# A change to a kernel

A Trainium2 kernel in raw Bass. Each change is traced through the code before it is run; then its result is given, and at the end why.

## The inputs

From the reference program:

~~~python
D_MODEL = 1024
BATCH = 1
SEQ = 256
DEPTH = 2
PLE_DIM = 256
R_HEADS = 4
R_DK = 64
R_DV = 128
R_CHUNK = 128
ROPE_BASE = 10000.0
M_HEADS = 4
M_DK = 64
M_DV = 128
M_CHUNK = 64
M_CONV = 4
AB_MIX = R_HEADS * R_DV + M_HEADS * M_DV
AB_SIZES = (R_HEADS * R_DK, R_HEADS * R_DK, R_HEADS * R_DV, R_HEADS * R_DV,
            M_HEADS * M_DK, M_HEADS * M_DK, M_HEADS * M_DV, M_HEADS * M_DV,
            M_HEADS, M_HEADS)
AB_COLS = sum(AB_SIZES)
N_HEADS = 16
N_KV_GROUPS = 2
HEAD_DIM = 64
CMP_BLOCK = 32
CMP_STRIDE = 16
CMP_HIDDEN = 256
SLC_BLOCK = 64
N_SELECT = 16
WINDOW = 512
Q_BLOCK = 128
NSA_SIZES = (N_HEADS * HEAD_DIM,) + (N_KV_GROUPS * HEAD_DIM,) * 6 + (N_HEADS * 3,)
NSA_COLS = sum(NSA_SIZES)
D_FF = 2816
FFN_CONV = 3
NEG = -1e30
BIG = 1e30
EPS = 1e-6
GRID_W = 64
CTX_LEN = 256
N_EVEN = (DEPTH + 1) // 2
N_ODD = DEPTH // 2
FOURIER_GROUPS = 4
FOURIER_GROUP_DIM = 128
FOURIER_WIDTH = FOURIER_GROUPS * FOURIER_GROUP_DIM
CONV_GROUPS = 4
CONV_WIDTH = 512
def setup_inputs(seed=0):
    out = dict(first_inputs(seed))
    for name, value in second_inputs(seed + 1).items():
        if name != "x":
            out[name + "_2"] = value
    return out
def setup_inputs(seed=0):
    import zlib
    import numpy as np
    out = dict(_drawn_inputs(seed))
    spreads = {}
    factors = {'ab_conv_b': 4.736,
     'ab_ret_norm_g': 5.344,
     'ab_ig_b': 8.0,
     'ab_m_norm_g': 5.768,
     'nsa_norm_g': 7.436,
     'nsa_q_norm_g': 8.0,
     'nsa_k_norm_g': 8.0,
     'nsa_cmp_pos_k': 8.0,
     'nsa_gate_b': 6.603,
     'ffn_norm_g': 2.882,
     'ffn_conv_b': 4.158,
     'ple_norm_g': 4.304,
     'ple_gate_norm_g': 8.0,
     'ctx_2': 13.323,
     'b_mod_2': 5.339,
     'norm_mix_g_2': 7.407,
     'norm_ffn_g_2': 36.559,
     'q_norm_g_2': 64.0,
     'k_norm_g_2': 64.0,
     'sink_logit_2': 8.0,
     'b_router_g_2': 57.612,
     'b_router_e_2': 64.0,
     'nsa_cmp_pos_v': 5.985,
     'c_ctx_2': 2.701}
    for name, (base, spread) in spreads.items():
        noise = np.random.default_rng([zlib.crc32(name.encode()), seed]).standard_normal(out[name].shape)
        drawn = base * np.exp(spread * noise) if base else spread * noise
        out[name] = __import__('jax').numpy.asarray(drawn.astype(out[name].dtype))
    for name, factor in factors.items():
        out[name] = (out[name] * factor).astype(out[name].dtype)
    return out
~~~

## The kernel

This version passes the check below. Parts that the changes do not touch are left out, as marked.

~~~python
from contextlib import ExitStack
import numpy as np
import concourse.bass as bass
from concourse import mybir
F32 = mybir.dt.float32
I32 = mybir.dt.int32
U32 = mybir.dt.uint32
ALU = mybir.AluOpType
ACT = mybir.ActivationFunctionType
AXX = mybir.AxisListType.X
P = 128
D = 1024
T = 256
KC = D // P
# ... lines 15 to 18 left out
NC_CMP = (T - 32) // 16 + 1
NE = 32
FE = 512
CAP = 64
# ... lines 23 to 28 stand in the diff
        a = np.asarray(a, np.float64)
        full = np.zeros((P, a.shape[1]))
        full[:a.shape[0]] = a
        entries.append((name, full))
# ... lines 33 to 73 left out
    add("iota", np.broadcast_to(np.arange(P), (P, P)))
# ... lines 75 to 77 left out
    add("token", i[:, None] + P * np.arange(4)[None, :] - NO_TOKEN)
    late = ("ident", "eps", "ones", "up_to", "iota", "number_in_slot", "token", "axcos0", "axsin0", "band0", "axcos1", "axsin1", "band1")
# ... lines 80 to 98 left out
def param_table(x):
# ... lines 100 to 114 left out
    items += [(f"b_mod{i}{v}", pk(x["b_mod_2"][i, D * v:D * v + D])) for i in range(2) for v in range(6)]
# ... lines 116 to 131 left out
    def step(self, instr, *keys):
        instr.then_inc(self.sem, 1)
        self.n += 1
        for k in keys:
            assert (self.name, k) not in self.table or self.table[self.name, k] == self.n, k
            self.table[self.name, k] = self.n
        return instr
    def settle(self):
        self.eng.wait_ge(self.sem, self.n)
def build_program(nc, a, out, table, PARAM_AT, stop=None):
    ctx = ExitStack()
    with ctx:
# ... lines 144 to 147 left out
        X = sb("resid", 4 * D)[:, :].rearrange("p (t d) -> p t d", t=4)
        HTF = sb("normed_t", KC * 512)[:, :]
        HT = HTF.rearrange("p (k t) -> p k t", k=KC)
        XS = sb("scaled", 2 * D)[:, :].rearrange("p (t d) -> p t d", t=2)
        ring = sb("ring", RING * 4096)
        CST = sb("consts", CONST_AT["decay0"][0] + 7760)
        Z = sb("arena", 12288)
        GB = sb("rows_bcast", 2 * D)[:, :].rearrange("p (t d) -> p t d", t=2)
# ... lines 156 to 159 left out
        PS = ctx.enter_context(nc.psum_tensor("psum", [P, 8, 512], F32))
        slots = [ring[:, i * 4096:(i + 1) * 4096] for i in range(RING)]
        sems = {n: sem(f"{n}_done") for n in ("pe", "act", "dve", "pool")}
# ... lines 163 to 168 left out
        def cst(name, rows=P):
            o, n = CONST_AT[name]
            return CST[0:rows, o:o + n]
        ident = cst("ident")
        def upto(who, key):
            return table.get((who, key), 1)
# ... lines 175 to 187 left out
        on = lambda st: stop is None or order.index(st) <= order.index(stop)
# ... lines 189 to 205 left out
        def mod_tile(i, m_):
            w = a["w_mod_2"][i].rearrange("(p k) n -> p k n", k=KC)
            wtile(f"mod{i}.{m_}", (lambda s: s.rearrange("p (k n) -> p k n", k=4),
                                   w[:, 4 * (m_ % 2):4 * (m_ % 2) + 4, D * (m_ // 2):D * (m_ // 2) + D]))
        def ffn_tiles(i):
# ... lines 211 to 220 left out
            for d in range(6):
                nk = min(4, FC - 4 * d)
                wtile(f"ffn{i}.down{d}",
                      (lambda s, nk=nk: s[:, 0:nk * D].rearrange("p (c n) -> p c n", n=D),
# ... lines 225 to 278 left out
            for i in range(2):
                if moe_at[i] == n + 1:
                    before_moe[i] = list(last)
        def W(name):
# ... lines 283 to 288 stand in the diff
        rows_written = [sem(f"mod_rows{i}_written") for i in range(2)]
        modc_loaded = [sem(f"mod_columns{i}_loaded") for i in range(2)]
        gates_written = [sem(f"gate_rows{i}_written") for i in range(2)]
        gate_loaded = [sem(f"gate{j}_loaded") for j in range(4)]
# ... lines 293 to 337 left out
        def norm_table(ac, p):
            p.step(ac.activation(SM[0:1, 824:825], cst("eps", 1), ACT.Sqrt))
        def norm_act_tile(ac, p, name, t):
            p.step(ac.activation(XS[:, t % 2, :], X[:, t, :], ACT.Square, accum_out=SM[:, 800 + t:801 + t]))
            p.settle()
            p.step(ac.activation(SM[:, 804 + t:805 + t], SM[:, 800 + t:801 + t], ACT.Sqrt, bias=cst("eps"), scale=1.0 / D), f"{name}.rs{t}")
# ... lines 344 to 351 left out
        def norm_scale(dv, p, name, t):
# ... lines 353 to 355 left out
            p.step(dv.tensor_scalar(XS[:, t % 2, :], X[:, t, :], SM[:, 808 + t:809 + t], None, ALU.mult), f"{name}.xs{t}")
        def norm_dve(dv, p, name, tiles, g, shift=None, scaled=()):
# ... lines 358 to 362 left out
        def norm_columns(dv, p, name, tiles, g, shift=None):
            for t in tiles:
                for hf in range(1 if (name, t) in SHARED else 2):
                    dv.wait_ge(sems["pe"], upto("pe", f"{name}.tr{t}{hf}"))
                    if shift is not None:
# ... lines 368 to 373 left out
                        continue
# ... lines 375 to 410 left out
        def ab_pe(te):
# ... lines 412 to 474 left out
            def ml_scores(h):
# ... lines 476 to 479 left out
                p.step(pe.matmul(PS[:, 1, 0:256], cst(f"head{h}", 4), G4, start=True, stop=True), f"ml.gb{h}")
# ... lines 481 to 534 left out
        def ab_act(ac, p):
# ... lines 536 to 557 left out
            p.step(ac.activation(gates4[:, 256:512], gates4[:, 256:512], ACT.Ln, bias=cst("ones", 4)[:, 0:1]), "ab.ln")
# ... lines 559 to 603 left out
        def head_norm_sums(dv, p, tag):
            for t in range(2):
                dv.wait_ge(sems["act"], upto("act", f"{tag}.sq{t}"))
                p.step(dv.tensor_reduce(SR2[:, t, 0:4], h4(RTMP[:, 2 * t:2 * t + 2, :].rearrange("p a b -> p (a b)")), AXX, ALU.add))
# ... lines 608 to 617 left out
        def ab_dve(dv, p):
            norm_dve(dv, p, "n.ab", (0, 1), lambda t: g_ab)
            dv.wait_ge(consts_loaded, 16)
            for t in range(2):
# ... lines 622 to 624 left out
                cs = cst(f"cos{t}").unsqueeze(1).to_broadcast([P, 8, 32])
                sn = cst(f"sin{t}").unsqueeze(1).to_broadcast([P, 8, 32])
# ... lines 627 to 652 left out
            p.step(dv.tensor_tensor_scan(LN, cst("ones", 4), lf, 0.0, ALU.mult, ALU.add))
# ... lines 654 to 659 left out
            def ret_decay(h):
                dv.wait_ge(sems["pe"], upto("pe", f"ret.s{h}"))
                p.step(dv.tensor_tensor(PB[:, h, :], PS[:, h % 2, 0:384], cst(f"decay{h}"), ALU.mult), f"ret.p{h}")
# ... lines 663 to 678 left out
            def ml_causal(h):
# ... lines 680 to 682 left out
                p.step(dv.tensor_tensor(PB[:, h, :], PS[:, 0, 0:384], cst("causal_mul"), ALU.mult), f"ml.ps{h}")
# ... lines 684 to 732 left out
            for t in range(2):
                for n in range(2):
# ... lines 735 to 737 left out
                    xr = X[:, t, 512 * n:512 * n + 512]
# ... lines 739 to 762 left out
        def mod_sum(te, i, v):
            te.eng.wait_ge(sems["dve"], upto("dve", f"mod{i}.{2 * v + 1}.used"))
            te.take(3, "dve", f"mod{i}.row{v}")
            for r in range(2):
                for h in range(2):
                    g = 32 * (2 * r + h)
                    m = te.eng.matmul(PS[g:g + 32, 3, :], cst("ones")[:, 0:32], MACC[:, v % 2, r, 512 * h:512 * h + 512], start=True, stop=True)
# ... lines 770 to 775 left out
        def mod_row_act(ac, i, v):
            ac.wait_ge(sems["dve"], upto("dve", f"mod{i}.row{v}"))
            for r in range(2):
                ac.dma_start(mod_dram[i, r, D * v:D * v + D].rearrange("(h n) -> h n", h=2), MROW[64 * r:64 * r + 64:32, :])\
                    .then_inc(rows_written[i], 16)
        def mod_columns_pool(po, i):
            po.wait_ge(rows_written[i], 32 * 6)
            for r in range(2):
                po.dma_start(MODC[:, i, r], mod_dram[i, r].rearrange("(v p k) -> p v k", v=6, p=P)).then_inc(modc_loaded[i], 16)
            po.wait_ge(sems["dve"], upto("dve", f"mod{i}.col"))
            for v in (2, 5):
                for r in range(2):
                    po.dma_start(mod_dram[i, r, D * v:D * v + D].rearrange("(p k) -> p k", p=P), MODC[:, i, r, v, :])\
# ... lines 789 to 803 left out
        DOWN_V = GB[:, 0, 0:512]
# ... lines 805 to 821 left out
        def ffn_pe(te, i):
# ... lines 823 to 834 left out
            def taken(which, reader):
                te.take(DOWN_BANK[which], *reader)
            def down(d):
                te.weights(f"ffn{i}.down{d}")
                for j in (2 * d, 2 * d + 1):
                    first = j % 2 == 0
                    pe.wait_ge(sems["dve"], upto("dve", f"ffn{i}.g{2 * j + 1}"))
                    if j == 0:
                        taken(1, ("act", f"ffn{i}.v"))
                        taken(2, ("dve", f"ffn{i}.x11"))
# ... lines 845 to 849 left out
                    if j == 0:
                        taken(7, ("dve", f"ffn{i}.x21"))
                        taken(5, ("dve", f"ffn{i}.x22"))
# ... lines 853 to 856 left out
                    if j == 0:
                        taken(6, ("dve", f"ffn{i}.u2"))
                        taken(4, ("dve", f"ffn{i}.res11"))
                    product(6, (j,))
                    product(4, (j,))
                    if j == 0:
                        taken(3, ("dve", f"ffn{i}.res10"))
# ... lines 864 to 1135 left out
        NST = Z[:, 11862:12102]
# ... lines 1137 to 1401 left out
        def nsa_dve(dv, p):
# ... lines 1403 to 1509 left out
            st = [NST[:, 100 + 32 * t:116 + 32 * t] for t in range(2)]
# ... lines 1511 to 1552 left out
            for w in range(n + 2):
                for u in range(2):
                    if w < n:
# ... lines 1556 to 1560 left out
                        for a_ in range(2):
                            o, q = L * a_, 16 * (w // 4) + 8 * a_ + 2 * (w % 4) + u
                            p.step(dv.tensor_tensor_reduce(NB[w % 3][:, u, o:o + L], PS[:, 2 * (w % 2) + u, o:o + L],
                                                           cst("causal_add")[:, P * (1 - t):256], -1.0, 3e38, ALU.add, ALU.min, NMX[:, q:q + 1]),
# ... lines 1565 to 1594 left out
            for t in range(2):
                for n in range(2):
# ... lines 1597 to 1599 left out
                    xr = X[:, t, 512 * n:512 * n + 512]
# ... lines 1601 to 1614 left out
        ET2 = {"a": quarter(Z[:, 5120:6144]), "c": quarter(GB[:, 0, :]), "h": quarter(Z[:, 8192:9216]), "b": quarter(GB[:, 0, :])}
        ET3 = {"a": quarter(Z[:, 6144:7168]), "c": quarter(GB[:, 1, :]), "h": quarter(Z[:, 9216:10240]), "b": quarter(GB[:, 1, :])}
# ... lines 1617 to 1633 left out
        def em_pe(te):
# ... lines 1635 to 1698 left out
            for n in range(9):
                if n < 8:
                    s_, g = n // 4, n % 4
                    te.take(4 + n % 2, "act", f"em.fx{n}")
                    for t2 in range(2):
                        m = pe.matmul(PS[:, 4 + n % 2, 0:256], EA[:, 2 * s_ + t2, P * g:P * g + P], cst(f"dft{t2}"), start=t2 == 0, stop=t2 == 1)
                    p.step(m, f"em.f{n}")
                if n >= 1:
# ... lines 1707 to 1711 left out
                    pe.matmul(PS[:, 6 + v % 2, 0:256], cst("dft_cos"), EFX[:, v % 2, 0:256], start=True, stop=False)
                    p.step(pe.matmul(PS[:, 6 + v % 2, 0:256], cst("dft_nsin"), EFX[:, v % 2, 256:512], start=False, stop=True), f"em.g{v}")
# ... lines 1714 to 1771 left out
        def residual(dv, p, tag, who, src, t, n, gate, key, buf):
            xr = X[:, t, 512 * n:512 * n + 512]
# ... lines 1774 to 1776 left out
        def em_dve(dv, p):
# ... lines 1778 to 1892 left out
            def plain(q):
                dv.wait_ge(sems["pe"], upto("pe", f"em.o2{q}"))
                residual(dv, p, "em", "pe", PS[:, OUT_BANK[1][q], :], q, 0, GB[:, 0, :], f"em.res0{q}", RES[:, q, :])
# ... lines 1896 to 1899 left out
            def block_out(which, q, part, t, n, key):
                summed(which, q, part, RES[:, q, :], key)
                p.settle()
                residual(dv, p, "em", "pe", RES[:, q, :], t, n, GB[:, t // 2, :], f"em.res{n}{t}", RES[:, q, :])
# ... lines 1904 to 2062 left out
        def at_dve(dv, p):
# ... lines 2064 to 2068 left out
            def head_norm(key, src, ng, o, g, free):
                dv.wait_ge(sems["act"], upto("act", key + ".sq"))
                s = WST[:, o:o + ng]
                p.step(dv.tensor_reduce(s, WSQ[:, 0:64 * ng].rearrange("p (h e) -> p h e", h=ng), AXX, ALU.add))
# ... lines 2073 to 2083 left out
            def rotate(t, ng, dsts, key):
                x = WN[:, 0:64 * ng].rearrange("p (h a s e) -> p h a s e", h=ng, a=2, s=2)
                b = lambda c: cst(c).rearrange("p (a e) -> p a e", a=2).unsqueeze(1).to_broadcast([P, ng, 2, 16])
# ... lines 2087 to 2121 left out
            for w in range(n + 2):
                for u in range(2):
                    if w < n:
# ... lines 2125 to 2129 left out
                        p.step(dv.tensor_tensor_reduce(WB[w % 3][:, u, :], PS[:, 2 * (w % 2) + u, :], cst(f"band{t}"), -1.0, WNS[:, h:h + 1],
# ... lines 2131 to 2159 left out
            for t in range(2):
                for n in range(2):
# ... lines 2162 to 2164 left out
                    residual(dv, p, "at", "pe", PS[:, 4 + 2 * t + n, :], t, n, GB[:, 0, :], f"at.res{n}{t}", RES[:, t % 2, :])
# ... lines 2166 to 2172 left out
        DEAD = CST[:, CONST_AT["decay0"][0]:][:, 0:7760]
        ROUTER = PRM[:, 0:288].rearrange("p (k n) -> p k n", k=8)
        TOKEN_IN = DEAD[:, 7680:7744].rearrange("p (c t) -> p c t", c=PAIRS)
        SLOT_GATE = DEAD[:, 7744:7760]
# ... lines 2177 to 2183 left out
        class Experts:
            def __init__(self, layer, nt, following):
                self.l, self.nt, self.following = layer, nt, following
                self.lanes = 2 if nt == 4 else 4
                self.cap, self.groups = P // self.lanes, NE // self.lanes
                self.tiles = 3 * NE
                self.over_row = cst("iota") if nt == 4 else DEAD[:, 3456:3456 + CAP]
# ... lines 2191 to 2194 left out
                self.xm_written = s("inputs_written")
# ... lines 2196 to 2199 left out
                self.free = "yx" if nt == 2 else "yc"
                self.unit_bank = [(5, 0, 1)[i % 3] for i in range(2 * nt)]
                self.selected = s("over_selection_steps")
                self.picked, self.xa = s("over_rows_picked"), s("over_rows_copied")
                self.t1, self.m1, self.t2, self.m2 = s("over_rows_turned"), s("over_hidden_ready"), s("over_hidden_turned"), s("over_block_ready")
                self.xt, self.sl, self.y = s("over_rows_t_copied"), s("over_silu_done"), s("over_block_copied")
                self.h, self.g = s("over_hidden_copied"), s("over_gated_done")
# ... lines 2207 to 2212 stand in the diff
                own = [slots[slot_of[n]] for n in self.owners]
                mid, top = Z[:, 4096:8192], Z[:, 8192:12288]
                rest = DEAD[:, 2944:3584]
                if nt == 4:
                    self.homes = ["free", "own0", "own1", "own2", "own4", "own3", "top", "mid", "normed"]
                    self.slots = [DEAD[:, 3584:7680], own[0], own[1], own[2], own[4], own[3], top, mid, HTF]
                    self.YW = [DEAD[:, 0:1024], DEAD[:, 1024:2048]]
                    self.turned, self.hidden_t, self.pick_at = DEAD[:, 2048:3072], XSF[:, 0:512], DEAD[:, 3072:3584]
                else:
                    at_tables = CST[:, CONST_AT["axcos0"][0]:][:, 0:4096]
                    self.homes = ["free", "own0", "own1", "own2", "mid", "top", "tables", "own3", "own4", "parts", "normed"]
                    parts = [X[:, 2:4, :].rearrange("p t d -> p (t d)"), GB[:, 1, :], Z[:, 2048:3072]]
                    self.slots = [DEAD[:, 3584:7680], own[0], own[1], own[2], mid, top, at_tables, own[3], own[4], parts, HTF]
                    self.YW = [XSF[:, 0:1024], XSF[:, 272:400]]
# ... lines 2227 to 2233 left out
                self.PICK = self.pick_at.rearrange("p (t n) -> p t n", t=nt)
# ... lines 2235 to 2245 left out
                self.OHW = self.YW[1][:, 0:64 * nt].rearrange("p (t k e) -> p t k e", t=nt, k=2)
                self.FIRST = R[:, 560:560 + self.lanes * nt].rearrange("p (t h) -> p t h", t=nt)
                self.SEL = XSF[:, 1280:1280 + P * nt].rearrange("p (t h r) -> p t h r", t=nt, h=self.lanes)
                self.TM = SM[:, 256:256 + 64 * nt].rearrange("p (t k e) -> p t k e", t=nt, k=2)
# ... lines 2250 to 2252 left out
                self.HR = (self.YW[0] if nt == 4 else rest)[:, 0:2 * self.cap * nt].rearrange("p (t k r) -> p t k r", t=nt, k=2)
# ... lines 2254 to 2258 left out
                self.rk, self.qq, self.st, self.sl_, self.ov = [q(i, 2 * nt).rearrange("p (t k) -> p t k", t=nt) for i in range(7, 12)]
# ... lines 2260 to 2279 left out
            def load_weights(self, sp, n):
# ... lines 2281 to 2284 left out
                elif home == "free":
                    if self.l:
                        sp.wait_ge(sems["pe"], upto("pe", moe[0].done_with(moe[0].last_in(0))))
                elif home in ("tables", "parts"):
                    sp.wait_ge(sems["dve"], upto("dve", "at.y3"))
                elif home == "normed":
                    sp.wait_ge(sems["pe"], upto("pe", f"{self.L}.xmt{self.nt - 1}1"))
                elif home == "mid":
                    sp.wait_ge(sems["dve"], upto("dve", "em.res03" if self.nt == 4 else "at.y3"))
                elif home == "top" and self.nt == 4:
                    sp.wait_ge(sems["pe"], upto("pe", "em.out0.used"))
                elif home == "top":
# ... lines 2297 to 2323 left out
            def sp(self, sp, tiles):
# ... lines 2325 to 2333 left out
                with sp.If(n > 0):
                    sp.dma_start(self.OXM[:, 0:self.nt, :], xm_dram[0:P * self.nt, :].rearrange("(t p) d -> p t d", p=P)).then_inc(self.o_rows, 16)
                    with sp.Fori(0, n) as j:
                        sp.wait_ge(self.y, j + 1)
                        e = sp.value_load(OVF[0:1, bass.ds(j, 1)], min_val=0, max_val=NE - 1)
                        for k in range(3):
                            src = self.w[k][bass.ds(e, 1)].rearrange("a (p k) n -> p (a k n)", p=P)
# ... lines 2341 to 2345 left out
                    load_tile(sp, name, parts)
            def pe_turn(self, te, c):
                pe, p, L, b = te.eng, te.p, self.L, c % 2
                pe.wait_ge(self.rows_in[b], 16 * (c // 2) + 16 * b)
# ... lines 2350 to 2356 stand in the diff
                for hf in range(2):
                    for j in range(4):
                        m = pe.transpose(PS[:, hf, P * j:P * j + P], XG[:, b, 512 * hf + P * j:512 * hf + P * j + P], ident)
                    p.step(m, f"{L}.turn{hf}.{c}")
# ... lines 2361 to 2369 left out
            def pe_hidden(self, te, c, q):
# ... lines 2371 to 2376 left out
                for k in range(KC):
                    if (q, k) == (0, 4):
                        pe.wait_ge(sems["dve"], upto("dve", f"{L}.xt1.{c}"))
                    for h in range(self.lanes):
                        r = slice(self.cap * h, self.cap * h + self.cap)
# ... lines 2382 to 2385 left out
            def pe_out(self, te, c):
                pe, p, L = te.eng, te.p, self.L
                last = c == self.groups - 1
                ending = last and self.nt == 2
                if ending:
                    pe.matmul(PS[:, 6, 0:384], ident, CST[:, 0:384], start=True, stop=True)
                pe.wait_ge(sems["dve"], upto("dve", f"{L}.prod.{c}"))
# ... lines 2393 to 2399 stand in the diff
                self.loaded(pe, c, 2)
                pe.wait_ge(sems["act"], upto("act", f"{L}.hgt.{c}"))
                def product(n, rows_):
                    if c >= 1 and 0 in rows_:
                        pe.wait_ge(sems["dve"], upto("dve", f"{L}.{self.free}{n}.{c - 1}"))
                    for j in rows_:
                        for h in range(self.lanes):
                            r = slice(self.cap * h, self.cap * h + self.cap)
                            m = pe.matmul(PS[r, 6 + n, :], self.HGT[:, j, r], self.weights(c, 2, h, D * j + 512 * n, 512),
# ... lines 2409 to 2411 left out
                if ending:
# ... lines 2413 to 2419 left out
                elif last:
# ... lines 2421 to 2428 left out
            def pe_combine(self, te, c, part):
                pe, p, L = te.eng, te.p, self.L
                pe.wait_ge(sems["dve"], upto("dve", f"{L}.pick.{c}"))
                for i in part:
                    t, n = self.units[i]
                    pe.wait_ge(sems["dve"], upto("dve", f"{L}.{('yx', 'yc')[t // 2]}{n}.{c}"))
                    if i >= 3:
                        pe.wait_ge(sems["dve"], upto("dve", f"{L}.add{i - 3}.{c}"))
                    elif i == 1 and self.nt == 2:
                        pe.wait_ge(sems["act"], upto("act", f"{L}.xt0.{min(c + 1, self.groups - 1)}"))
                    elif i and c + 2 < self.groups:
                        wait(pe, *(("act", f"{L}.xt0.{c + 2}") if i == 1 else ("dve", f"{L}.xt1.{c + 2}")))
                    m = pe.matmul(PS[:, self.unit_bank[i], :], self.PICK[:, t, :], self.YW[t // 2][:, 512 * n:512 * n + 512], start=True, stop=True)
                    p.step(m, f"{L}.sum{i}.{c}")
            def pe_slot_gates(self, te):
# ... lines 2444 to 2446 left out
                for t, k in choices:
                    for h in range(self.lanes):
                        m = pe.matmul(PS[self.cap * h:self.cap * h + self.cap, 5, 0:self.groups], self.HR[:, t, k, :], self.OHW[:, t, k, h::self.lanes],
                                      start=(t, k) == choices[0], stop=(t, k) == choices[-1])
                p.step(m, f"{L}.gates")
            def pe(self, te):
# ... lines 2453 to 2501 left out
                ones, blocks = cst("ones")[:, 0:P], PS[:, b, 0:32 * (nt + 1)].rearrange("p (t e) -> p t e", e=NE)
                pe.matmul(blocks, cst("up_to"), self.CT, start=True, stop=False)
# ... lines 2504 to 2515 left out
                for t, k in choices:
                    for h in range(self.lanes):
                        m = pe.matmul(PS[self.cap * h:self.cap * h + self.cap, 5, 0:self.groups], self.HR[:, t, k, :], self.OHT[:, t, k, h::self.lanes],
                                      start=(t, k) == choices[0], stop=(t, k) == choices[-1])
                p.step(m, f"{L}.lists")
                for c in range(self.groups):
# ... lines 2522 to 2526 left out
                            pe.matmul(PS[:, 6, :], ident, CST[:, 0:512], start=True, stop=True)
                    self.pe_hidden(te, c, 1)
                    late = self.nt == 2 and c == 0
                    if c + 1 < self.groups and not late:
# ... lines 2531 to 2537 stand in the diff
                        n = pe.value_load(OVF[0:1, 16:17], min_val=0, max_val=15)
                    self.pe_out(te, c)
                    if late:
                        self.pe_turn(te, 1)
# ... lines 2542 to 2596 left out
            def act(self, ac, p, after):
# ... lines 2598 to 2633 left out
                ac.activation(SM[0:1, 831:832], cst("ones", 1)[:, 0:1], ACT.Copy).then_inc(self.y, 1)
# ... lines 2635 to 2649 left out
                p.step(ac.activation(SM[0:1, 830:831], cst("ones", 1)[:, 0:1], ACT.Copy), f"{L}.stored")
# ... lines 2651 to 2663 left out
            def dve(self, dv, p):
                L, nt, l, cap, last = self.L, self.nt, self.l, self.cap, self.groups - 1
                def do(instr, *key):
                    p.step(instr, *key)
                    p.settle()
# ... lines 2669 to 2680 left out
                iota = cst("iota")[:, 0:NE]
                bc = lambda v, n: v.unsqueeze(2).to_broadcast([P, v.shape[1], n])
                gl, el = self.LG[:, :, 0:4], self.LG[:, :, 4:36]
                i4 = iota[:, 0:4].unsqueeze(1).to_broadcast([P, nt, 4])
                do(dv.tensor_reduce(self.gm, gl, AXX, ALU.max))
                do(dv.tensor_tensor(self.GO, gl, bc(self.gm, 4), ALU.is_equal))
                do(dv.scalar_tensor_tensor(out=self.GO, in0=self.GO, scalar=-64.0, in1=i4, op0=ALU.mult, op1=ALU.add))
                do(dv.tensor_reduce(self.tmp, self.GO, AXX, ALU.min))
                do(dv.tensor_tensor(self.GO, self.GO, bc(self.tmp, 4), ALU.not_equal))
# ... lines 2690 to 2697 left out
                for t in range(nt):
                    p.step(dv.max_index(EIDX[:, 8 * t:8 * t + 8], self.M8[:, t], el[:, t]))
                p.settle()
                do(dv.tensor_copy(self.IF, EIDX[:, 0:8 * nt].rearrange("p (t n) -> p t n", t=nt)))
                do(dv.tensor_tensor(self.OH, self.IF[:, :, 0:2].unsqueeze(3).to_broadcast([P, nt, 2, NE]),
                                    iota.unsqueeze(1).unsqueeze(1).to_broadcast([P, nt, 2, NE]), ALU.is_equal))
                do(dv.tensor_tensor(self.CT[:, 0:nt, :], self.OH[:, :, 0, :], self.OH[:, :, 1, :], ALU.add), f"{L}.ct")
# ... lines 2705 to 2709 left out
                def in_slots(hot, numbers):
                    n = numbers.shape[2]
                    if nt == 4:
                        return dv.tensor_tensor(hot, numbers.unsqueeze(3).to_broadcast([P, nt, n, cap]),
                                                cst("number_in_slot").unsqueeze(1).unsqueeze(1).to_broadcast([P, nt, n, cap]), ALU.is_equal)
                    every = [P, nt * n, 8, 4]
                    number_in_slot = cst("iota")[:, 1:33].rearrange("p (b a) -> p a b", b=4)
                    return dv.tensor_tensor(hot.rearrange("p t n (a b) -> p (t n) a b", b=4),
                                            numbers.rearrange("p t n -> p (t n)").unsqueeze(2).unsqueeze(3).to_broadcast(every),
                                            number_in_slot.unsqueeze(1).to_broadcast(every), ALU.is_equal)
                p.step(dv.tensor_tensor(self.OHT, self.OH, cst("token")[:, 0:nt].unsqueeze(2).unsqueeze(3).to_broadcast([P, nt, 2, NE]), ALU.mult))
                dv.wait_ge(sems["pe"], upto("pe", f"{L}.rank"))
                rank = PS[:, 4, 0:32 * nt].rearrange("p (t e) -> p t e", t=nt)
                do(dv.tensor_tensor(self.FIRST, rank[:, :, 0:self.lanes], self.CT[:, 0:nt, 0:self.lanes], ALU.mult))
                p.step(in_slots(self.SEL, self.FIRST), f"{L}.sel")
                do(dv.tensor_tensor(self.TM, self.OH, per_choice(rank.unsqueeze(2)), ALU.mult))
                do(dv.tensor_reduce(self.rk, self.TM, AXX, ALU.add))
                p.step(in_slots(self.HR, self.rk), f"{L}.hot")
# ... lines 2728 to 2730 left out
                do(dv.tensor_scalar(LIST[:, 0:self.groups], PS[:, 5, 0:self.groups], float(NO_TOKEN), None, ALU.add), f"{L}.list")
                for t in range(nt):
                    p.step(dv.tensor_scalar(TOKEN_IN[:, 0:self.groups, t], PS[:, 5, 0:self.groups], float(NO_TOKEN - P * t), None, ALU.add))
                dv.wait_ge(sems["act"], upto("act", f"{L}.gexp"))
                do(dv.tensor_reduce(self.gv, self.G2, AXX, ALU.add))
                do(dv.reciprocal(self.gv, self.gv))
                dv.wait_ge(sems["act"], upto("act", f"{L}.dexp"))
                do(dv.tensor_scalar(self.tmp, self.g0, 1.0, None, ALU.add))
                do(dv.reciprocal(self.tmp, self.tmp))
                do(dv.tensor_tensor(self.tmp, self.tmp, self.gv, ALU.mult))
                do(dv.tensor_copy(self.GW[:, :, 0:1], self.tmp.unsqueeze(2)))
                do(dv.tensor_tensor(self.GW[:, :, 1:2], self.tmp.unsqueeze(2), self.g0.unsqueeze(2), ALU.mult))
                p.step(dv.tensor_tensor(self.OHW, self.OH, four(self.GW, NE), ALU.mult), f"{L}.ohw")
                BIG = 1.5 * 2 ** 23
                c_if = self.IF[:, :, 0:2]
                p.step(dv.tensor_scalar(self.EX, self.CNT, -1.0 - (cap - 1) / 2, 1.0 / cap, ALU.add, ALU.mult))
                do(dv.tensor_scalar(self.qq, self.rk, -(cap + 1) / 2, 1.0 / cap, ALU.add, ALU.mult))
                p.step(dv.tensor_scalar(self.EX, self.EX, BIG, None, ALU.add))
                do(dv.tensor_scalar(self.qq, self.qq, BIG, None, ALU.add))
                p.step(dv.tensor_scalar(self.EX, self.EX, -BIG, 0.0, ALU.add, ALU.max))
                do(dv.tensor_scalar(self.qq, self.qq, -BIG, None, ALU.add))
                do(dv.tensor_tensor_scan(self.END, cst("ones")[:, 0:32], self.EX, 0.0, ALU.mult, ALU.add))
                do(dv.tensor_tensor(self.STA, self.END, self.EX, ALU.subtract))
                p.step(dv.tensor_tensor(self.TM, self.OH, per_choice(self.STA.unsqueeze(1).unsqueeze(1)), ALU.mult))
                p.step(dv.scalar_tensor_tensor(out=self.rk, in0=self.qq, scalar=-float(cap), in1=self.rk, op0=ALU.mult, op1=ALU.add))
                p.step(dv.scalar_tensor_tensor(out=self.sl_, in0=self.qq, scalar=float(NE - 1), in1=c_if, op0=ALU.add, op1=ALU.subtract))
                do(dv.tensor_scalar(self.ov, self.qq, 1.0, None, ALU.min))
                do(dv.tensor_reduce(self.st, self.TM, AXX, ALU.add))
                do(dv.tensor_tensor(self.st, self.st, self.sl_, ALU.add))
                do(dv.tensor_tensor(self.st, self.st, self.ov, ALU.mult))
                do(dv.tensor_tensor(self.st, self.st, c_if, ALU.add))
                do(dv.scalar_tensor_tensor(out=self.rb, in0=self.st, scalar=float(cap), in1=self.rk, op0=ALU.mult, op1=ALU.add))
                dv.tensor_scalar(self.rb, self.rb, -float(cap * NE + 1), None, ALU.add).then_inc(self.selected, 1)
                do(dv.tensor_copy(self.EO[:, 16:17], self.END[0:1, 31:32]))
                do(dv.tensor_copy(GWK[:, 0:2 * nt].rearrange("p (t k) -> p t k", t=nt), self.GW))
                do(dv.tensor_tensor(self.EC, self.END[0:1].unsqueeze(1).to_broadcast([1, 16, 32]),
                                    iota[0:1, 0:16].unsqueeze(2).to_broadcast([1, 16, 32]), ALU.is_le))
# ... lines 2768 to 2779 stand in the diff
                    xr = X[:, t, 512 * n:512 * n + 512]
                    p.step(dv.tensor_tensor(xr, xr, PS[:, self.unit_bank[i], :], ALU.add), f"{L}.add{i}.{c}", *keys)
                for c in range(self.groups):
                    early = 0 if nt == 4 or c == 0 else 2 if c < last else 4
# ... lines 2784 to 2789 left out
                    if c + 1 < self.groups and not late:
                        self.dve_xt(dv, p, c + 1)
                    if c == 0:
                        dv.wait_ge(sems["pe"], upto("pe", f"{L}.gates"))
# ... lines 2794 to 2807 stand in the diff
                        if (c, n, nt) == (last, 0, 2):
                            add(c, 0)
                            add(c, 1)
                    if late:
                        self.dve_xt(dv, p, 1)
                with dv.If(n_over > 0):
                    if nt == 2:
                        dv.tensor_scalar(self.over_row, cst("iota")[:, 0:CAP], float(cap), float(NO_TOKEN), ALU.is_ge, ALU.mult).then_inc(self.over_row_made, 1)
                        dv.wait_ge(self.over_row_made, 1)
                        dv.tensor_tensor(self.over_row, self.over_row, cst("iota")[:, 0:CAP], ALU.add).then_inc(self.over_row_made, 1)
                        dv.wait_ge(self.over_row_made, 2)
                    with dv.Fori(0, n_over) as j:
                        dv.wait_ge(self.selected, 6 * j + 1)
                        dv.tensor_tensor(self.ohit, four(self.rb, CAP), row_of(self.over_row, CAP), ALU.is_equal).then_inc(self.selected, 1)
                        dv.wait_ge(self.selected, 6 * j + 2)
                        dv.tensor_tensor(self.OS, self.ohit[:, :, 0, :], self.ohit[:, :, 1, :], ALU.add).then_inc(self.selected, 1)
                        dv.tensor_scalar(self.rb, self.rb, -float(cap), None, ALU.add).then_inc(self.selected, 1)
# ... lines 2825 to 2834 left out
                        for i, (t, h) in enumerate(self.units):
                            dv.wait_ge(self.made, 2 * nt * j + i + 1)
                            cols = slice(512 * h, 512 * h + 512)
                            dv.tensor_tensor(self.OUT, PS[:, (5, 0)[i % 2], :], GB[:, t // 2, cols], ALU.mult).then_inc(self.added, 1)
                            dv.wait_ge(self.added, 4 * nt * j + 2 * i + 1)
                            dv.tensor_tensor(X[:, t, cols], X[:, t, cols], self.OUT, ALU.add).then_inc(self.added, 1)
# ... lines 2841 to 2855 left out
            def pool(self, po):
                L = self.L
                for t in range(self.nt):
                    po.wait_ge(sems["act"], upto("act", f"{L}.xm{t}0"))
                    po.wait_ge(sems["act"], upto("act", f"{L}.xm{t}1"))
                    po.dma_start(xm_dram[P * t:P * t + P, :], XM[:, t, :]).then_inc(self.xm_written, 16)
                po.wait_ge(sems["dve"], upto("dve", f"{L}.list"))
                po.wait_ge(self.xm_written, 16 * self.nt)
                for c in range(1, self.groups):
# ... lines 2865 to 2870 stand in the diff
                po.dma_start(GB[:, r, :], mod_dram[layer, r:r + 1, D * v:D * v + D].to_broadcast([P, D])).then_inc(gate_loaded[j], 16)
        @block.sync
        def _(sp):
            sp.dma_start(X[:, 0:2, :], a["x"].rearrange("o (t p) d -> p (o t) d", p=P)).then_inc(x_loaded, 16)
            sp.dma_start(CST[:, 0:P + 1], a["consts"][:, 0:P + 1]).then_inc(ident_loaded, 16)
            sp.dma_start(PRM[:, :], a["params"]).then_inc(params_loaded, 16)
            for i_, (name, parts) in enumerate(stream[:moe_at[0]]):
# ... lines 2878 to 2880 left out
                if i_ == 8:
                    sp.dma_start(X[:, 2:4, :], a["ctx_2"].rearrange("o (t p) d -> p (o t) d", p=P)).then_inc(ctx_loaded, 16)
# ... lines 2883 to 2888 left out
            for n in range(2):
                for t in range(2):
                    sp.wait_ge(sems["dve"], upto("dve", (f"moe1.x{t}" if n else "moe1.left") if on("out") else "end"))
                    cols = slice(512 * n, 512 * n + 512)
                    sp.dma_start(out[0, P * t:P * t + P, cols], X[:, t, cols]).then_inc(out_sem, 16)
            sp.wait_ge(out_sem, 64)
        @block.gpsimd
        def _(po):
            p = Progress("pool", sems["pool"], po, table)
            po.wait_ge(ring_sem[slot_of["ab.mqk"]], need["ab.mqk"])
            for i in range(2):
                po.dma_start(GB[:, i, :], a["ple_norm_g"][i:i + 1, :].to_broadcast([P, D])).then_inc(emb_sem[i], 16)
            if on("mod"):
                mod_columns_pool(po, 0)
                mod_columns_pool(po, 1)
                for i in range(2):
                    po.wait_ge(gates_written[i], 16 * 4)
                po.wait_ge(sems["pe"], upto("pe", "em.b.used"))
                gate_rows(po, 0, 0, 2)
            if on("moe0"):
                po.wait_ge(sems["dve"], upto("dve", "em.res03"))
                gate_rows(po, 1, 0, 5)
                moe[0].pool(po)
            if on("at"):
                po.wait_ge(sems["dve"], upto("dve", "moe0.end"))
                gate_rows(po, 2, 1, 2)
            if on("out"):
                po.wait_ge(sems["dve"], upto("dve", "at.res11"))
                gate_rows(po, 3, 1, 5)
                moe[1].pool(po)
# ... lines 2919 to 3005 left out
def kernel(**inputs):
# ... lines 3007 to 3010 left out
    for _ in range(2):
        nc = _bacc.Bacc("TRN2", target_bir_lowering=False, num_devices=1, dynamic_dma_scratch_size=2048)
        arrays, aps = {}, {}
        for name, v in {**inputs, "consts": CONST, "params": params}.items():
            v = np.ascontiguousarray(v)
            arrays[f"in_{name}"] = v
            aps[name] = nc.dram_tensor(f"in_{name}", v.shape, mybir.dt.from_np(v.dtype), kind="ExternalInput").ap()
        out = nc.dram_tensor("out_0", (1, T, D), F32, kind="ExternalOutput").ap()
# ... lines 3019 to 3021 left out
~~~

## The check

Each version is built for the chip and then run in the instruction-level simulator with its race detector on. The run must end, and the outputs must be finite and agree with the reference within bounds. A version can fail by a data race, a semaphore race, a deadlock, NaN or inf, wrong values, a read of memory that it has not written, or a refusal by the build. The simulator fills memory that was never written with NaN and refuses most reads of bytes that still belong to an earlier tile. The race detector takes semaphore waits and drains, with what follows from them, as order. Queue order serves between TensorE's matmuls and transposes, except in the row-tile case below; on another engine it does not order a compute instruction's write after an earlier compute instruction's read, whatever the distance. It also counts as data races, when nothing orders them, two engines on one PSUM bank and 32-partition quadrant, reads included; two matmuls from different row tiles of one tiling mode into one bank and quadrant; and two Pool instructions in which different Q7 cores both read or both write the same 16 partitions, the cores being counted from each operand's start partition. A wait on an engine's compute instruction covers its earlier compute instructions. Most reads of SBUF or PSUM bytes last written under another tensor's name are refused, padding included.

## Change 1, to the kernel above

~~~diff
--- before.py
+++ after.py
@@ -23,6 +23,7 @@
 RING = 5
 PAIRS = NE // 2
 NO_TOKEN = 16384
+ASIDE = 3
 def constant_table():
     entries = []
     def add(name, a):
@@ -283,6 +284,7 @@
             return slots[slot_of[name]]
         mod_dram = nc.dram_tensor("mod_rows", (2, 2, 6 * D), F32, kind="Internal").ap()
         xm_dram = nc.dram_tensor("expert_inputs", (4 * P, D), F32, kind="Internal").ap()
+        aside_dram = nc.dram_tensor("outputs_aside", (ASIDE * P, D), F32, kind="Internal").ap()
         OVF, EIDX = sb("overflow_blocks", 20, I32), sb("expert_index", 32, U32)
         GWK = sb("choice_gates", 8)
         LIST = sb("token_of_slot", PAIRS, I32)
@@ -2207,6 +2209,10 @@
                 self.slots_turned, self.slots_of = s("over_slots_turned"), s("over_slots_copied")
                 self.block, self.made, self.added = s("over_outputs_copied"), s("over_sums_ready"), s("over_sums_added")
                 self.o_loaded, self.o_rows = s("over_loaded"), s("over_inputs_loaded")
+                self.aside = ASIDE if nt == 4 else 0
+                self.aside_written, self.aside_in = s("aside_written"), s("aside_rows_in")
+                self.aside_steps = [(t, k) for t in range(nt) for k in range(2)] if nt == 4 else []
+                self.STAGE, self.AIDX = Z[:, 2048:3072], EIDX
                 self.w = [a[f"w{j}_2"][layer] for j in (1, 3, 2)]
                 self.rb = RB[:, 0:2 * nt].rearrange("p (t k) -> p t k", t=nt)
                 self.owners = sorted((n for n in before_moe[layer]), key=[n for n, _ in stream].index)
@@ -2350,7 +2356,7 @@
                 if c >= 1:
                     pe.wait_ge(sems["act"], upto("act", f"{L}.xt0.{c - 1}"))
                     pe.wait_ge(sems["dve"], upto("dve", f"{L}.xt1.{c - 1}"))
-                if c >= 3:
+                if c >= 3 and c - 3 >= self.aside:
                     pe.wait_ge(sems["dve"], upto("dve", f"{L}.add{2 * self.nt - 1}.{c - 3}"))
                 if c >= 2 and self.nt == 2:
                     pe.wait_ge(sems["dve"], upto("dve", f"{L}.add1.{c - 2}"))
@@ -2393,7 +2399,7 @@
                 for j in range(4):
                     m = pe.transpose(PS[:, 4, P * j:P * j + P], HP[:, j::4], ident)
                 p.step(m, f"{L}.hidt.{c}")
-                if c >= 1 and not ending:
+                if c - 1 >= self.aside and not ending:
                     self.pe_combine(te, c - 1, (2 * self.nt - 2, 2 * self.nt - 1))
                 if ending:
                     pe.matmul(PS[:, 6, 0:384], ident, CST[:, 0:384], start=True, stop=True)
@@ -2531,7 +2537,7 @@
                         self.pe_turn(te, c + 1)
                     if c == 0:
                         self.pe_slot_gates(te)
-                    elif self.nt == 4:
+                    elif self.nt == 4 and c - 1 >= self.aside:
                         self.pe_combine(te, c - 1, range(2 * self.nt - 2))
                     if c == 1:
                         pe.wait_ge(sems["dve"], upto("dve", L + ".over"))
@@ -2768,12 +2774,34 @@
                 do(dv.tensor_reduce(self.EO[:, 0:16], self.EC, AXX, ALU.add))
                 do(dv.tensor_scalar(self.EO[:, 0:16], self.EO[:, 0:16], float(NE - 1), None, ALU.min))
                 do(dv.tensor_copy(OVF[0:1, 0:17], self.EO[:, 0:17]), L + ".over")
+                if self.aside:
+                    for t in (0, 2):
+                        hits = self.TM.rearrange("p t k e -> p (t k e)").rearrange("p (t k r) -> p t k r", t=2, k=2)
+                        do(dv.tensor_tensor(hits, self.HR[:, t:t + 2], cst("iota")[:, 1:1 + cap].unsqueeze(1).unsqueeze(1).to_broadcast([P, 2, 2, cap]),
+                                            ALU.mult))
+                        do(dv.tensor_reduce(self.st[:, t:t + 2], hits, AXX, ALU.add))
+                    p.step(dv.tensor_scalar(self.qq, self.st, 0.0, float(NO_TOKEN), ALU.is_equal, ALU.mult))
+                    do(dv.scalar_tensor_tensor(out=self.st, in0=c_if, scalar=float(cap), in1=self.st, op0=ALU.mult, op1=ALU.add))
+                    do(dv.scalar_tensor_tensor(out=self.AIDX[:, 0:2 * nt].rearrange("p (t k) -> p t k", t=nt), in0=self.st, scalar=-1.0, in1=self.qq,
+                                               op0=ALU.add, op1=ALU.add), f"{L}.aside_at")
                 def weighted(c, n, kind):
                     if kind == 0:
                         dv.wait_ge(sems["pe"], upto("pe", f"{L}.out{n}.{c}"))
                     cols = slice(512 * n, 512 * n + 512)
                     p.step(dv.scalar_tensor_tensor(out=self.YW[kind][:, cols], in0=PS[:, 6 + n, :], scalar=SLOT_GATE[:, c:c + 1],
                                                    in1=GB[:, kind, cols], op0=ALU.mult, op1=ALU.mult), f"{L}.{('yx', 'yc')[kind]}{n}.{c}")
+                def aside(c, n):
+                    if n == 0 and c >= 2:
+                        dv.wait_ge(self.aside_written, 16 * (c - 1))
+                    dv.wait_ge(sems["pe"], upto("pe", f"{L}.out{n}.{c}"))
+                    p.step(dv.tensor_scalar(self.YW[c % 2][:, 512 * n:512 * n + 512], PS[:, 6 + n, :], SLOT_GATE[:, c:c + 1], None, ALU.mult),
+                           f"{L}.yc{n}.{c}")
+                def take_aside(i):
+                    t, k = self.aside_steps[i]
+                    dv.wait_ge(self.aside_in, 16 * i + 16)
+                    do(dv.tensor_tensor(self.STAGE, self.STAGE, GB[:, t // 2, :], ALU.mult))
+                    do(dv.tensor_tensor(X[:, t, :], X[:, t, :], self.STAGE, ALU.add))
+                    p.step(dv.memset(self.STAGE, 0.0), f"{L}.taken{i}")
                 def add(c, i, *keys):
                     t, n = self.units[i]
                     dv.wait_ge(sems["pe"], upto("pe", f"{L}.sum{i}.{c}"))
@@ -2794,14 +2822,25 @@
                         p.step(dv.tensor_copy(SLOT_GATE[:, 0:self.groups], PS[:, 5, 0:self.groups]))
                         p.settle()
                         dv.wait_ge(gate_loaded[1 + 2 * l], 32 - 16 * l)
-                    else:
+                    elif c - 1 >= self.aside:
                         for i in range(early, 2 * nt):
                             add(c - 1, i)
-                    p.step(dv.tensor_tensor(self.PICK[:, 0:nt, :], cst("iota").unsqueeze(1).to_broadcast([P, nt, P]),
-                                            TOKEN_IN[:, c, 0:nt].unsqueeze(2).to_broadcast([P, nt, P]), ALU.is_equal), f"{L}.pick.{c}")
+                    if self.aside and c == 1:
+                        dv.wait_ge(self.xm_written, 16 * nt)
+                        p.step(dv.memset(self.STAGE, 0.0), f"{L}.taken-1")
+                    if 0 <= c - self.aside - 1 < len(self.aside_steps):
+                        take_aside(c - self.aside - 1)
+                    if c >= self.aside:
+                        p.step(dv.tensor_tensor(self.PICK[:, 0:nt, :], cst("iota").unsqueeze(1).to_broadcast([P, nt, P]),
+                                                TOKEN_IN[:, c, 0:nt].unsqueeze(2).to_broadcast([P, nt, P]), ALU.is_equal), f"{L}.pick.{c}")
                     if c == 1:
                         n_over = dv.value_load(OVF[0:1, 16:17], min_val=0, max_val=15)
+                    if self.aside and c == self.aside:
+                        dv.wait_ge(self.aside_written, 16 * self.aside)
                     for n in range(2):
+                        if c < self.aside:
+                            aside(c, n)
+                            continue
                         for kind in range(nt // 2):
                             if (c, n, kind) != (last, 1, 1):
                                 weighted(c, n, kind)
@@ -2865,6 +2904,19 @@
                     po.wait_ge(sems["pe"], upto("pe", f"{L}.turn1.{max(c - 2, 0)}"))
                     po.indirect_dma_start(XG[:, c % 2, :], None, xm_dram[:, :], bass.IndirectOffsetOnAxis(ap=LIST[:, c:c + 1], axis=0),
                                           bounds_check=4 * P - 1, oob_is_err=False).then_inc(self.rows_in[c % 2], 16)
+                    if 0 <= c - 3 < self.aside:
+                        po.wait_ge(sems["dve"], upto("dve", f"{L}.yc1.{c - 3}"))
+                        po.dma_start(aside_dram[P * (c - 3):P * (c - 3) + P, :], self.YW[(c - 3) % 2]).then_inc(self.aside_written, 16)
+                    i = c - 2 - self.aside
+                    if 0 <= i < len(self.aside_steps):
+                        t, k = self.aside_steps[i]
+                        if i == 0:
+                            po.wait_ge(self.aside_written, 16 * self.aside)
+                            po.wait_ge(sems["dve"], upto("dve", f"{L}.aside_at"))
+                        po.wait_ge(sems["dve"], upto("dve", f"{L}.taken{i - 1}"))
+                        po.indirect_dma_start(self.STAGE, None, aside_dram[:, :],
+                                              bass.IndirectOffsetOnAxis(ap=self.AIDX[:, 2 * t + k:2 * t + k + 1], axis=0),
+                                              bounds_check=self.aside * P - 1, oob_is_err=False).then_inc(self.aside_in, 16)
         moe = [Experts(0, 4, "n.mix1" if on("at") else None), Experts(1, 2, None)] if on("moe0") else None
         def gate_rows(po, j, layer, v):
             for r in range(2 - layer):
~~~

### Trace

1. The hunks, in order.
- `ASIDE = 3` is a new constant, and `aside_dram` is a new DRAM tensor of 384 rows by 1024.
- `Experts.__init__` gains semaphores `aside_written` and `aside_in`, eight (t, k) steps for nt = 4, `STAGE = Z[:, 2048:3072]` and `AIDX = EIDX`.
- `pe_turn` drops the `add7.{c-3}` wait for c = 3, 4, 5 in layer 0.
- `pe_out` and `pe` drop the combines of groups 0, 1 and 2 there.
- `dve` gains an index block after `.over`, writing `TM`, `st`, `qq` and `AIDX`, and gains `aside` and `take_aside`. `PICK` is built only from c = 3.
- `pool` gains three stores to `aside_dram` and eight gathers into `STAGE`.
- Layer 1 has `self.aside = 0` and no steps, so its guards reduce to the old conditions.

2. Shapes of the index block. For nt = 4, lanes = 2, cap = 64 and groups = 16. `TM` is `SM[:, 256:512]`, 256 columns. Viewed as (t=2 k=2 r=64) it is again 256 columns. `HR[:, t:t+2]` is [P,2,2,64] and the iota slice 1:65 has 64 columns. The reduction writes `st[:, t:t+2]`, [P,2,2]. All agree.

3. Are the row numbers right? The slot lists use `h::self.lanes`, so expert e sits in group e//2, lane e%2, at row 64*(e%2)+r for column r of `HR`. In `aside_dram` group c starts at 128c, so the row is 64e+r. The code forms 64*c_if + st - 1, plus 16384 where st is 0. Experts 0 to 5 give 0 to 383. Higher rows exceed `bounds_check=383` and leave the zeros of the memset. The table `number_in_slot` is left out; the layer-1 branch uses the numbers 1 to 32, each once. The largest value is exact in fp32.

4. Ordering inside that block, instruction by instruction. `do` is step plus `p.settle()`, which waits until the engine's semaphore reaches n; `p.step` alone only increments.
- `do(tensor_tensor(hits, ...))`: settled, and `TM` was last read by the settled reduction into `st`.
- `do(tensor_reduce(self.st[:, t:t+2], ...))`: settled; the second trip's `hits` write therefore follows the first reduction.
- `p.step(dv.tensor_scalar(self.qq, self.st, 0.0, float(NO_TOKEN), ALU.is_equal, ALU.mult))`: reads all of `st`, with no settle.
- `do(dv.scalar_tensor_tensor(out=self.st, in0=c_if, ..., in1=self.st, ...))`: writes all of `st`.
Is anything between the read of `st` by the first and the write by the second? No wait stands there. The settle inside the second `do` comes after its own issue. The preceding settle covers the reduction, not the `qq` instruction. This is a write after an earlier read on VectorE, and the check says queue order does not order that.

5. Could other code make the pair legal? The old block nearby has unsettled steps as well: `rk` is rewritten in a step after `do(qq ...)` had settled its last reader; `sl_` reads `qq`, and the next instruction writes `ov`, a different buffer; `EX` is stepped between settled `qq` instructions. In the over loop, `rb` is rewritten only after `wait_ge(self.selected, 6 * j + 2)` covers its reader. None of these supplies a wait for the new pair. The pair is a true overlap of the same 8 columns, so the race stands on every schedule of layer 0. The last instruction of the block reads `st` and `qq` after a settle, so both values are complete there.

6. Next, `aside_written`. Pool at c = 3 waits `yc1.0` and stores group 0. At c = 4 it waits `turn1.2` and `yc1.1` and stores group 1. Both add 16 to the same semaphore. VectorE at c = 2, n = 0 executes `dv.wait_ge(self.aside_written, 16 * (c - 1))`, that is 16. Can store 1 be in flight at that wait? `yc1.1` completes before VectorE reaches it, and `turn1.2` comes from PE's c = 1 trip. Nothing on Pool waits for store 0. The Trainium skill's DMA page says that two DMAs in flight sharing one semaphore can let a wait pass on the later one's increments. So 16 may come from a mixture, and `YW[0]` may be overwritten while store 0 still reads it. This is a second fault, a semaphore race, met later than step 4.

7. The other waits on it: VectorE at c = 3 and Pool before gather 0 both ask for 48, the full total of three stores, so they are sound. Store 2 needs `yc1.2`, which follows the wait for 16.

8. `aside_in`: gather i is issued at Pool c = i+5 after `taken{i-1}`, and VectorE takes it at c = i+4 waiting 16i+16. Gather i+1 follows `taken{i}`, itself after that wait. One gather is in flight at a time. For i = 0 Pool needs `turn1.3`, made in PE's c = 2 trip; for i = 7, c = 12, it needs `turn1.10`, made at PE's c = 9, while VectorE stands at c = 11. No cycle shows.

9. `STAGE`: the first memset is behind `xm_written` at 64, all four stores, so the stores' reads of `XM` are closed. Where `XG` and `OXM` lie is left out. `take_aside` settles both arithmetic steps before its memset, and Pool waits for that memset.

10. The removed combines: `product` waits `yc{n}.{c-1}`, and `aside` sets that key. `PICK` for c = 3 precedes the first combine. The dropped `add7` waits guarded banks 0 and 1 against sums that no longer exist for those groups. `HR` and `OHW`, lying in `YW[0]` and `YW[1]`, are read by the gates matmuls; VectorE waits `.gates` at c = 0 before either is overwritten.

11. Weighing: the earliest fault is the unsettled read of `self.st` by the `qq` instruction followed by the write of `self.st`, before the group loop and on every schedule. The shared count on `aside_written` comes later and would be reported as a semaphore race if it were first. The values themselves look right. The forecast is a data race on `st`.

Verdict before the run: it fails with a data race (chance of passing: 6 in 100).

### Result

The version failed with a semaphore race.

~~~text
SemaphoreRace: DVE (I-4425) waits for semaphore $152 moe0_aside_written >= 16, which can be met by Pool (I-843) (incremented it to 16) and also by Pool (I-849) (incremented it to 32): on hardware the wait may pass after either.
~~~

## Trying a fix

Step 6 found this: I-843 is store 0 and I-849 store 1, both counted by I-4425, VectorE's wait for 16. Store 1 must be issued after store 0's completion. Step 4's unsettled `self.st` pair was not reported, but needs its settle too.

~~~diff
--- before.py
+++ after.py
@@ -2781,5 +2781,5 @@
                                             ALU.mult))
                         do(dv.tensor_reduce(self.st[:, t:t + 2], hits, AXX, ALU.add))
-                    p.step(dv.tensor_scalar(self.qq, self.st, 0.0, float(NO_TOKEN), ALU.is_equal, ALU.mult))
+                    do(dv.tensor_scalar(self.qq, self.st, 0.0, float(NO_TOKEN), ALU.is_equal, ALU.mult))
                     do(dv.scalar_tensor_tensor(out=self.st, in0=c_if, scalar=float(cap), in1=self.st, op0=ALU.mult, op1=ALU.add))
                     do(dv.scalar_tensor_tensor(out=self.AIDX[:, 0:2 * nt].rearrange("p (t k) -> p t k", t=nt), in0=self.st, scalar=-1.0, in1=self.qq,
@@ -2907,4 +2907,6 @@
                     if 0 <= c - 3 < self.aside:
                         po.wait_ge(sems["dve"], upto("dve", f"{L}.yc1.{c - 3}"))
+                        if c > 3:
+                            po.wait_ge(self.aside_written, 16 * (c - 3))
                         po.dma_start(aside_dram[P * (c - 3):P * (c - 3) + P, :], self.YW[(c - 3) % 2]).then_inc(self.aside_written, 16)
                     i = c - 2 - self.aside
~~~

Each store now follows the full count of the one before, so an increment beyond 16 comes after those that VectorE's wait counted. No cycle arises, since store 0 waits only for `yc1.0` and earlier rows. The settle orders the read of `st` before its rewrite. The remaining risk is memory laid out in left-out lines: `STAGE` against `XG` or `OXM`, and the reused `TM` columns. A pass is more likely than not. Chance of passing: 70 in 100.

The patched version passed the check.

The pass confirms that chaining the three stores closes the semaphore race; the patched version was not run on a chip. The chain gives up the overlap of stores. In the failing run VectorE passed the unsettled pair before the wait that was reported, so for the check "needs its settle too" is wrong. "store 0 waits only for `yc1.0` and earlier rows" is false: Pool's queue also waits for `turn1.1` first. "both counted by I-4425" is loose: the wait for 16 counts one store's total, and either store's increments can meet it. "must be issued after store 0's completion" is too strict: ordering store 1 after VectorE's wait for 16 would also have been safe. The memory risks were guesses at left-out lines.

## Why change 1 failed

An increment that a `>=` wait did not count is safe when it is ordered after the wait or after the increments that the wait counted, and store 1's was ordered after neither; the semaphore model of the check applies this. Before the change no printed DMA read `YW`: TensorE read it, and in layer 0 VectorE's waits on TensorE, for `.gates` at group 0 and for the sums after that, guarded each rewrite in the group loop.

The values on a chip could be wrong (not run): with a mixed count, group 2 may overwrite `YW[0]` while store 0 still reads it.

The trace in hindsight. Step 6 found the reported fault, with the right wait, stores and buffer. Steps 4 and 5 traced, and step 11 ranked above it, the read of `self.st` by the `qq` instruction followed by the write `out=self.st`, called a race "on every schedule". The failing run did not report that pair, so step 11's forecast of a data race was wrong. The trace's reading followed the printed words of the check, but the failing run had executed the unsettled pair on VectorE before I-4425 and did not report it, so the check did not need the settle.

The semaphore race had the firmer proof: the gates of store 1, `yc1.1` and `turn1.2`, can both be met without store 0's completion, and a skill page names the hazard. That was enough to forecast it beside the data race instead of ranking it lower because it "comes later". The patched version does not have the fault of step 6. Steps 7 and 8 recount correctly.

To carry over. When a change issues several DMAs on one semaphore and waits for a partial total, check whether the next DMA can be issued before that wait passes; if it can, and nothing orders it after the DMAs that were counted, the total does not say which DMA landed.
